# A change to a kernel

A Trainium2 kernel in raw Bass. Each change is traced through the code before it is run; then its result is given, and at the end why.

## The inputs

From the reference program:

~~~python
D_MODEL = 1024
BATCH = 1
SEQ = 512
DEPTH = 2
CTX_LEN = 256
GRID_W = 64
Q_BLOCK = 128
ROPE_THETA = 10000.0
EPS = 1e-6
F_GROUPS = 4
F_GROUP_DIM = 128
F_WIDTH = F_GROUPS * F_GROUP_DIM
MLA_HEADS = 8
MLA_Q_RANK = 256
MLA_KV_RANK = 256
MLA_NOPE_DIM = 64
MLA_ROPE_DIM = 32
MLA_QK_DIM = MLA_NOPE_DIM + MLA_ROPE_DIM
MLA_V_DIM = 64
MLA_WIDTH = MLA_HEADS * MLA_V_DIM
GQA_HEADS = 8
GQA_KV_HEADS = 2
GQA_GROUP = GQA_HEADS // GQA_KV_HEADS
GQA_HEAD_DIM = 64
GQA_WIDTH = GQA_HEADS * GQA_HEAD_DIM
GQA_KV_WIDTH = GQA_KV_HEADS * GQA_HEAD_DIM
N_BRANCHES = 3
D_FF = 4 * D_MODEL
N_MOD = 6
KV_COLS = MLA_KV_RANK + MLA_ROPE_DIM + 2 * GQA_KV_WIDTH
KV_SPLITS = (MLA_KV_RANK, MLA_KV_RANK + MLA_ROPE_DIM, MLA_KV_RANK + MLA_ROPE_DIM + GQA_KV_WIDTH)
REST_SPLITS = (F_WIDTH, F_WIDTH + MLA_Q_RANK, F_WIDTH + MLA_Q_RANK + GQA_WIDTH)
IN_COLS = KV_COLS + F_WIDTH + MLA_Q_RANK + GQA_WIDTH + N_BRANCHES * D_MODEL
HEAD_DIM = 64
N_A_LAYERS = DEPTH // 2
MEM_HEADS = 4
def setup_inputs(seed=0):
    out = dict(first_inputs(seed))
    for name, value in second_inputs(seed + 1).items():
        if name != "x":
            out[name + "_2"] = value
    return out
def setup_inputs(seed=0):
    import zlib
    import numpy as np
    out = dict(_drawn_inputs(seed))
    spreads = {}
    factors = {'ctx': 7.273,
     'b_ada': 4.072,
     'b_gate': 8.0,
     'mla_q_g': 8.0,
     'mla_kv_g': 8.0,
     'w_uq': 6.29,
     'w_uk': 6.879,
     'gqa_q_g': 8.0,
     'gqa_k_g': 8.0,
     'a_norm_2': 3.991,
     'a_q_norm_2': 8.0,
     'a_k_norm_2': 7.757,
     'a_lambda_q1_2': 3.689,
     'a_subln_2': 7.095,
     'kv_norm_2': 8.0,
     'b_norm_2': 8.0,
     'mem_norm_2': 8.0,
     'mem_q_norm_2': 8.0,
     'mem_k_norm_2': 8.0}
    for name, (base, spread) in spreads.items():
        noise = np.random.default_rng([zlib.crc32(name.encode()), seed]).standard_normal(out[name].shape)
        drawn = base * np.exp(spread * noise) if base else spread * noise
        out[name] = __import__('jax').numpy.asarray(drawn.astype(out[name].dtype))
    for name, factor in factors.items():
        out[name] = (out[name] * factor).astype(out[name].dtype)
    return out
~~~

## The kernel

This version passes the check below. Parts that the changes do not touch are left out, as marked.

~~~python
from collections import namedtuple
from contextlib import ExitStack, contextmanager
import itertools
from math import sqrt
import numpy as np
import concourse.bass as bass
from concourse import mybir
F32 = mybir.dt.float32
F32R = mybir.dt.float32r
I32 = mybir.dt.int32
ALU = mybir.AluOpType
ACT = mybir.ActivationFunctionType
AX_X = mybir.AxisListType.X
ds = bass.ds
P = 128
D = 1024
KD = D // P
S, M = 512, 256
T = S + M
XT, CT, NT = S // P, M // P, T // P
DEPTH = 2
EPS = 1e-6
H = 8
NOPE, ROT, QK = 64, 32, 96
HD = 64
# ... lines 26 to 30 left out
GATE_COL = QG_COL + 512
# ... lines 32 to 35 left out
HEADS = 2 * H
# ... lines 37 to 53 left out
        self.sem, self.n = sem, 0
class Chain:
    def __init__(self, sem):
        self.sem, self.base, self.k = sem, 0, 0
    def link(self, eng, ins):
        self.k += 1
        ins.then_inc(self.sem, 1)
        eng.wait_ge(self.sem, self.base + self.k)
# ... lines 62 to 74 left out
def bc(ap, axis, n):
    v = ap.unsqueeze(axis)
    shape = list(v.shape)
    shape[axis] = n
    return v.to_broadcast(shape)
def build(nc, A, out):
    ctx = ExitStack()
    with ctx:
        def sb(name, *shape, dt=F32):
            return ctx.enter_context(nc.sbuf_tensor(name, [P, *shape], dt))
# ... lines 85 to 90 left out
        def signal(name):
            return Signal(ctx.enter_context(nc.semaphore(name)))
# ... lines 93 to 100 left out
        U = placed("U", 34128)
# ... lines 102 to 118 left out
        P1 = view(0, NT, GATE_COL)
# ... lines 120 to 122 left out
        OT = view(at_ot, KD, T)
# ... lines 124 to 134 left out
        ps = ctx.enter_context(nc.psum_tensor("ps", [P, 8, 512], F32))
# ... lines 136 to 183 left out
        st_ready = signal("st_ready")
        p_ready = signal("p_ready")
        p_rounded = signal("p_rounded")
        p_split = signal("p_split")
        pv_done = signal("pv_done")
# ... lines 189 to 192 left out
        row_loaded = signal("row_loaded")
        j_ready = signal("j_ready")
        j_rounded = signal("j_rounded")
        j_split = signal("j_split")
        v_rounded = signal("v_rounded")
# ... lines 198 to 203 stand in the diff
        mac_taken = signal("mac_taken")
        mac_bias = signal("mac_bias")
        mac_stored = signal("mac_stored")
        w_rounded = [signal(f"w_rounded{s}") for s in range(SLOTS)]
        w_split = [signal(f"w_split{s}") for s in range(SLOTS)]
        credited = [mm_done, evac_done, act_done, dve_done, xn_ready, scores_ready, max_ready,
                    probs_ready, probsT_ready, probsT_sbuf, o_ready, o_done]
        dve_chain = Chain(ctx.enter_context(nc.semaphore("dve_chain")))
        act_chain = Chain(ctx.enter_context(nc.semaphore("act_chain")))
        streams = []
        def stream(n, parts, issue):
            streams.append((n, parts, issue))
        def rows(w, k=KD):
            return w.rearrange("(k p) n -> p k n", k=k)
        def slot(s, k, n, at=0):
# ... lines 219 to 223 left out
        def parts(hi_l, lo_l, hi_r, lo_r):
# ... lines 225 to 250 left out
        def gemm(G, mms, evac, depth, split=None, join=True, ready=None, loads=None, macs=None):
            n, parts, issue = streams[at_stream[0]]
            at_stream[0] += 1
            with block(join) as b:
# ... lines 255 to 272 left out
                def _(pe):
                    def body(i):
                        for s in range(SLOTS):
                            pe.wait_ge(ring_full[s].sem, i * (16 * parts) + ring_full[s].n + 16 * parts)
                            for g in range(G):
# ... lines 278 to 282 left out
                                for m, (bank, cols, pairs) in enumerate(mms(s, g, (s * G + g) % depth)):
                                    for k, (lhsT, rhs) in enumerate(pairs):
                                        piece = None
                                        if split and split[3] == 3 and m == k == 0 and g < 3:
                                            piece = g
                                        elif split and split[3] == 4 and g == 0 and k % 6 == 0:
                                            piece = k // 6
                                        if piece is not None:
                                            pe.wait_ge(w_split[s].sem, i * split[3] + (w_split[s].n + piece + 1))
# ... lines 292 to 296 left out
                if split:
                    name, cols, hi, pieces = split
                    one = cst[:, 1:2].to_broadcast([P, cols // pieces])
                    def splitter(eng):
                        def body(i):
                            for s in range(SLOTS):
                                eng.wait_ge(ring_full[s].sem, i * (16 * parts) + ring_full[s].n + 16 * parts)
                                for q in range(pieces):
                                    piece = slice(q * cols // pieces, (q + 1) * cols // pieces)
# ... lines 306 to 311 left out
                                    eng.wait_ge(w_rounded[s].sem, i * pieces + (w_rounded[s].n + q + 1))
# ... lines 313 to 335 left out
        def start():
            with block(False) as b:
                @b.sync
                def _(sp):
# ... lines 340 to 345 left out
                    sp.dma_start(X[:, XT:NT, :], A["ctx"].rearrange("a (t p) d -> p (a t) d", p=P)).then_inc(ctx_loaded.sem, 16)
# ... lines 347 to 356 left out
                def _(pool):
                    for sg in credited:
                        pool.sem_inc(sg.sem, CREDIT)
# ... lines 360 to 413 left out
        class Macs:
# ... lines 415 to 425 left out
            def store(self, sp, u):
                l, part, half = self.units[u]
# ... lines 428 to 431 left out
            def sp(self, sp, slot_index):
# ... lines 433 to 441 left out
                if u is not None:
                    l, part, half = self.units[u]
# ... lines 444 to 451 left out
            def load(self, sp, u, q):
                l, part, half = self.units[u]
# ... lines 454 to 459 left out
            def pieces(self, dve, slot_index, q0, q1):
# ... lines 461 to 495 left out
            def take(self, dve, slot_index):
# ... lines 497 to 499 left out
                l, part, half = self.units[u]
                dve.wait_ge(mac_summed.sem, self.base + u + 1)
                if part % 3 == 2:
                    dve.wait_ge(mac_bias.sem, 32 * (self.row_base + self.rows[u + 1]))
                    dve.tensor_tensor(MAC_ROW[0:2, :], ps[0:2, self.bank, :], MAC_ROW[0:2, :], ALU.add).then_inc(mac_taken.sem, 1)
                else:
                    at = part * KD + half * 4
                    m = modc[:, l, at:at + 4, 0:self.conds]
                    sums = ps[:, self.bank, 0:8].rearrange("p (a b) -> p a b", b=2)[:, :, 0:self.conds]
                    dve.tensor_tensor(m, m, sums, ALU.add).then_inc(mac_taken.sem, 1)
            def all_taken(self, eng):
                eng.wait_ge(mac_taken.sem, self.base + len(self.units))
        def small(l, b):
                @b.sync
                def _(sp):
                    with nc.allow_non_contiguous_dma("columns of small parameters"):
                        for part in range(2):
                            sp.dma_start(bgate[:, part, :], A["b_gate"][l].rearrange("(j p) -> p j", p=P)).then_inc(loaded.sem, 16)
# ... lines 518 to 571 left out
        def place_tile(act, p, l, part, t, bank):
# ... lines 573 to 575 left out
            for k in range(KD):
                last = act.activation(HT[:, k, tokens], ps[:, bank + k // 4, k % 4 * P:(k % 4 + 1) * P], ACT.Identity,
                                      scale=modc[:, l, (part + 1) * KD + k, who:who + 1],
# ... lines 579 to 655 left out
        def fourier(nt):
            parts = [(0, XT, S, 1)] + ([(XT, CT, M, S // M)] if nt > XT else [])
            with block() as b:
# ... lines 659 to 688 left out
                def _(act):
                    g = 0
                    for t0, n, toks, step in parts:
                        for f in range(4):
# ... lines 693 to 695 left out
                            for trig in range(2):
                                g += 1
                                act.wait_ge(mm_done.sem, mm_done.n + g)
                                act.activation(AB[:, trig, 0:toks], ps[:, trig, 0:toks], ACT.Copy,
                                               scale=sqrt(step)).then_inc(evac_done.sem, 1)
# ... lines 701 to 709 left out
        RS = stat[:, 128:128 + 96]
        TMP = view(at_att, 6144)
        def squares(dve, src, sums, width):
            shape = list(src.shape)[1:]
# ... lines 714 to 738 left out
        def prepare_vector(b, nt, nq):
# ... lines 740 to 743 left out
            sums = [(ckv, RS[:, 0:nt], 256), (cq, RS[:, 6:6 + nq], 256),
# ... lines 745 to 769 left out
        def transposes(jobs, stores=()):
            with block() as b:
# ... lines 772 to 781 left out
                def _(act):
                    for n, (srcs, evs) in enumerate(jobs):
                        act.wait_ge(mm_done.sem, mm_done.n + n + 1)
                        if before := sum(a < n and a % 2 == n % 2 for a, _, _ in stores):
                            act.wait_ge(tile_stored[n % 2].sem, tile_stored[n % 2].n + 16 * before)
# ... lines 787 to 793 left out
                def _(sp):
                    for after, dram, sbuf in stores:
                        sp.wait_ge(evac_done.sem, evac_done.n + after + 1)
                        sp.dma_start(dram, sbuf).then_inc(tile_stored[after % 2].sem, 16)
# ... lines 798 to 816 left out
        def up(nt, nq):
            n, parts, issue = streams[at_stream[0]]
# ... lines 819 to 831 left out
            with block() as b:
                @b.tensor
                def _(pe):
                    for s in range(2):
                        pe.wait_ge(ring_full[s].sem, ring_full[s].n + 16 * parts)
# ... lines 837 to 842 left out
                def _(act):
                    for g, (pairs, cols, dst, gain) in enumerate(groups):
# ... lines 845 to 848 left out
                        (act.activation(dst, src, ACT.Copy) if gain is None else
                         act.activation(dst, src, ACT.Copy, scale=gain)).then_inc(evac_done.sem, 1)
# ... lines 851 to 856 left out
                def _(dve):
                    qm = P1[:, 0:nq, F_COL:F_COL + 768].rearrange("p t (h d) -> p t h d", d=QK)
# ... lines 859 to 865 left out
                def _(pool):
                    kr = P1[:, 0:nt, KR_COL:KR_COL + ROT]
                    for h in range(H):
                        last = pool.tensor_copy(KF[:, 0:nt, h, NOPE:QK], kr)
                    last.then_inc(ones_ready.sem, 1)
                    pool.wait_ge(ones_ready.sem, ones_ready.n + 1)
            ones_ready.n += 1
            for s in range(2):
                ring_full[s].n += 16 * parts
            mm_done.n += len(groups)
            evac_done.n += len(groups)
        HB = 3
        PART = KD * 96
        homes = [("X", 0), ("X", 4 * T), ("U", at_ft + 4 * T)]
        QH, QL, KH, KL = [[rounded_view(f"{name}{i}", where, at + n * T, T) for i, (where, at) in enumerate(homes)]
                          for n, name in enumerate(("q_hi", "q_lo", "k_hi", "k_lo"))]
        VA = [rounded_view(f"v_hi{p}", "ring1", p * 1536, NT, P) for p in range(2)]
        VB = [rounded_view(f"v_lo{p}", "ring1", p * 1536 + 768, NT, P) for p in range(2)]
        PF = [ring[1][:, 3072 + i * 512:3072 + (i + 1) * 512] for i in range(HB)]
        PH = [rounded_view(f"p_hi{i}", "U", at_pr + i * 1024, 512) for i in range(HB)]
# ... lines 886 to 900 stand in the diff
            kbuf = lambda h: h % HB if mla(h) else (2, 0)[kv_of(h)]
            new_keys = lambda h: mla(h) or h in (H, H + H // KVH)
            new_values = lambda h: mla(h) or h in (H, H + 1, H + H // KVH, H + H // KVH + 1)
            row = lambda h: QH[h % HB][QK:QK + 1] if mla(h) else QL[h % HB][HD:HD + 1]
            pieces = {h: (["q", "k", "rest"] if new_keys(h) else ["q", "rest"] if ctx else ["q"]) for h in range(HEADS)}
            piece_at = list(itertools.accumulate([0] + [len(pieces[h]) for h in range(HEADS)]))
            values_at = list(itertools.accumulate([0] + [int(new_values(h)) for h in range(HEADS)]))
            maxima = [0, 1, 2, 3] + ([4] if ctx else [])
            MM = len(maxima)
# ... lines 910 to 916 stand in the diff
            def k_cols(h, t):
                c = KG_COL + (0 if mla(h) else kv_of(h) * HD)
                return KF[:, t, h, :] if mla(h) else P1[:, t, c:c + HD]
            def piece_parts(h, i):
                kind = pieces[h][i]
                if kind == "q":
                    return [("q", range(0, XT), 0)]
# ... lines 924 to 936 stand in the diff
                    for h in range(HEADS):
                        past(sp, n_taken, nt_0, h + 1)
                        sp.dma_start(row(h)[:, 0:nq * P].rearrange("a (t q) -> a t q", q=P).bitcast(F32),
                                     NMT[0:nq, :].bitcast(F32)).then_inc(row_loaded.sem, 16)
                        if h == H:
                            past(sp, pv_done, pv_0, H * UH)
                            hi_again(sp)
                @b.tensor
                def _(pe):
                    def piece(h, i):
                        n = piece_at[h] + i
                        past(pe, j_split, js_0, n)
                        for what, tiles, at in piece_parts(h, i):
                            for t in tiles:
                                src = q_cols(h, t) if what == "q" else k_cols(h, t)
                                c = at + t % XT * P
                                last = pe.transpose(ps[0:QK if mla(h) else HD, 4, c:c + P], src, ident[:, :])
                        last.then_inc(j_ready.sem, 1)
                    def maximum(h, m):
                        n = h * MM + m
                        past(pe, j_split, js_0, piece_at[h + 1])
                        past(pe, m_taken, mt_0, n)
                        past(pe, n_taken, nt_0, h)
                        d = QK if mla(h) else HD
                        q, k = QH[h % HB], KH[kbuf(h)]
# ... lines 962 to 966 left out
                        else:
                            for c in range(2):
                                last = pe.matmul(ps[:, c, 0:M], q[0:d, (XT + c) * P:(XT + c + 1) * P], k[0:d, S:T],
                                                 start=True, stop=True)
                        last.then_inc(m_ready.sem, 1)
                    def maxima_turned(h):
                        past(pe, m_taken, mt_0, (h + 1) * MM)
                        pe.transpose(ps[0:nq, 0, 0:P], NM[:, h % 2, 0:nq], ident[:, :]).then_inc(n_ready.sem, 1)
                    def scores(g):
                        h, j = g // UH, g % UH
                        if h >= HEADS:
                            return
                        past(pe, p_ready, p_0, g - 1)
                        if j == 0:
                            pe.wait_ge(row_loaded.sem, row_0 + 16 * (h + 1))
                        qh, ql, kh, kl = QH[h % HB], QL[h % HB], KH[kbuf(h)], KL[kbuf(h)]
                        for i in range(2 if j == 6 else 1):
                            t = XT + i if j == 6 else j
                            q = slice(S, T) if j == 6 else slice(0, S)
                            k = slice(t * P, (t + 1) * P)
                            o = ps[:, 2 + g % 2, i * M:(i + 1) * M] if j == 6 else ps[:, 2 + g % 2, :]
                            if mla(h):
# ... lines 989 to 991 left out
                            for n, (lhsT, rhs) in enumerate(pairs):
                                last = pe.matmul(o, lhsT, rhs, start=(n == 0), stop=(n == len(pairs) - 1))
                        last.then_inc(st_ready.sem, 1)
                    def values(g):
                        h, j = g // UH, g % UH
                        past(pe, p_split, psp_0, g + 1)
                        if j == 0:
                            past(pe, v_split, vs_0, values_at[h + 1])
                            past(pe, o_taken, o_0, h - 1)
                        if j == 6:
                            past(pe, o_taken, o_0, h)
                        va, vb, hi, lo = VA[h % 2], VB[h % 2], PH[g % HB], PL[g % HB]
                        for i in range(2 if j == 6 else 1):
                            t = XT + i if j == 6 else j
                            c = slice(i * M, (i + 1) * M) if j == 6 else slice(0, S)
                            o = ps[:, 7, 0:M] if j == 6 else ps[:, 5 + h % 2, :]
                            for n, (lhsT, rhs) in enumerate(((va, hi), (va, lo), (vb, hi))):
                                last = pe.matmul(o, lhsT[:, t, :], rhs[:, c], start=(n == 0 and t in (0, XT) and t == (XT if j == 6 else 0)),
# ... lines 1010 to 1035 stand in the diff
                        n = piece_at[h] + i
                        act.wait_ge(j_ready.sem, j_0 + n + 1)
                        w = QK if mla(h) else HD
                        for what, tiles, at in piece_parts(h, i):
                            c0, c1 = tiles[0] * P, (tiles[-1] + 1) * P
                            src = ps[0:w, 4, at:at + c1 - c0]
                            dst = QH[h % HB] if what == "q" else KH[kbuf(h)]
                            last = act.activation(dst[0:w, c0:c1], src, ACT.Copy)
                            if not mla(h):
                                again = KL[kbuf(h)][0:HD] if what == "k" else QH[h % HB][HD:P]
# ... lines 1046 to 1069 stand in the diff
                        n = piece_at[h] + i
                        if not mla(h) and pieces[h][i] == "k":
                            past(dve, st_ready, st_0, (h - HB + (0 if h == H else 1)) * UH)
                            dve.tensor_scalar(KL[kbuf(h)][HD:HD + 1, :], cst[HD:HD + 1, 1:2].to_broadcast([1, T]), 1.0, None,
                                              ALU.mult)
                        dve.wait_ge(j_rounded.sem, jr_0 + n + 1)
                        for what, tiles, at in piece_parts(h, i):
                            c0, c1 = tiles[0] * P, (tiles[-1] + 1) * P
                            src = ps[:, 4, at:at + c1 - c0]
                            w = QK if mla(h) else HD
                            hi = QH[h % HB] if what == "q" else KH[kbuf(h)]
                            lo = QL[h % HB][0:w] if what == "q" else KL[kbuf(h)][0:w] if mla(h) else KH[kbuf(h)][HD:P]
                            last = dve.tensor_tensor(lo[:, c0:c1], src[0:w], hi[0:w, c0:c1].bitcast(F32), ALU.subtract)
                        last.then_inc(j_split.sem, 1)
                    def maximum(h, m):
                        dve.wait_ge(m_ready.sem, m_0 + h * MM + m + 1)
                        if m < XT:
                            src = ps[:, 0:2, :].rearrange("p a b -> p (a b)")[:, 0:T]
                            dst = NM[:, h % 2, m:m + 1]
                        else:
                            src, dst = ps[:, 0:2, 0:M], NM[:, h % 2, XT:NT]
                        dve.tensor_reduce(dst, src, AX_X, ALU.max, negate=True).then_inc(m_taken.sem, 1)
                    def maxima_rows(h):
# ... lines 1093 to 1109 stand in the diff
                        ones = slice(HD, P) if p == 0 else slice(0, HD)
                        one = bc(cst[:, 1:2].to_broadcast([P, NT]), 2, HD)
# ... lines 1112 to 1139 stand in the diff
                        pool.tensor_tensor(PL[g % HB][:, :], PF[g % HB], PH[g % HB][:, :].bitcast(F32),
                                           ALU.subtract).then_inc(p_split.sem, 1)
                    def head_values(h):
                        if h >= HEADS or not new_values(h):
                            return
                        n = values_at[h]
                        p = h % 2
                        cols = slice(0, HD) if p == 0 else slice(HD, P)
                        src = VF[:, :, h * HD:(h + 1) * HD] if mla(h) else P1[:, :, VG_COL + kv_of(h) * HD:VG_COL + (kv_of(h) + 1) * HD]
                        past(pool, pv_done, pv_0, (h - 1) * UH)
                        pool.tensor_tensor(VA[p][:, :, cols], src, bc(cst[:, 1:2].to_broadcast([P, NT]), 2, HD),
                                           ALU.mult).then_inc(v_rounded.sem, 1)
                        pool.wait_ge(v_rounded.sem, vr_0 + n + 1)
                        pool.tensor_tensor(VB[p][:, :, cols], src, VA[p][:, :, cols].bitcast(F32),
                                           ALU.subtract).then_inc(v_split.sem, 1)
# ... lines 1155 to 1165 stand in the diff
            for sg in (m_ready, m_taken):
                sg.n += HEADS * MM
            for sg in (n_ready, n_taken, o_taken):
                sg.n += HEADS
            row_loaded.n += 16 * HEADS
            for sg in (j_ready, j_rounded, j_split):
                sg.n += piece_at[HEADS]
# ... lines 1173 to 1178 stand in the diff
        PR = [view(at_att + 4 * T + i * T, T) for i in range(2)]
        PT = [view(at_att + 6 * T + i * T, T) for i in range(2)]
        VS = [view(at_att + 8 * T + i * 384, NT, HD) for i in range(2)]
        NMX, SUM, RSM = stat[:, 224:226], stat[:, 226:228], stat[:, 228:232]
        def over_pairs(n, body):
# ... lines 1184 to 1188 left out
        def attention(heads, dim, units, head0, nkeys, dst, dst_col):
            U1 = len(units)
            UU = 2 * U1
            with block() as b:
# ... lines 1193 to 1208 left out
                def _(pe):
                    def body(i, first, end):
                        def at(sg, k):
                            return i * UU + sg.n + k
                        def scores(u):
                            s, (q, k0, k1) = u // U1 % 2, units[u % U1]
                            if u % U1 == 0:
                                pe.wait_ge(head_loaded[s].sem, i * 48 + head_loaded[s].n + 48 * (1 + u // UU))
                            pe.wait_ge(probs_ready.sem, at(probs_ready, u - 1))
                            for c in range(k0 * P, k1 * P, 512):
                                e = min(c + 512, k1 * P)
                                last = pe.matmul(ps[:, 2 * (u % 2) + (c - k0 * P) // 512, 0:e - c],
                                                 QS[s][0:dim, q * P:(q + 1) * P], KS[s][0:dim, c:e],
                                                 start=True, stop=True)
                            last.then_inc(scores_ready.sem, 1)
# ... lines 1224 to 1231 left out
                        def values(u):
                            s, (q, k0, k1) = u // U1 % 2, units[u % U1]
                            pe.wait_ge(probsT_sbuf.sem, at(probsT_sbuf, u + 1))
                            pe.wait_ge(o_done.sem, at(o_done, u - 1))
                            for t in range(k0, k1):
                                last = pe.matmul(ps[:, 6 + u % 2, 0:HD], PT[u % 2][:, (t - k0) * P:(t - k0 + 1) * P],
                                                 VS[s][:, t, :], start=(t == k0), stop=(t == k1 - 1))
                            last.then_inc(o_ready.sem, 1)
# ... lines 1240 to 1252 left out
                def _(dve):
                    def body(i, first, end):
                        def maximum(u):
                            q, k0, k1 = units[u % U1]
                            n = (k1 - k0) * P
                            dve.wait_ge(scores_ready.sem, i * UU + scores_ready.n + u + 1)
                            src = ps[:, 2 * (u % 2):2 * (u % 2) + 2, :].rearrange("p a b -> p (a b)")[:, 0:n]
                            dve.tensor_reduce(NMX[:, u % 2:u % 2 + 1], src, AX_X, ALU.max,
                                              negate=True).then_inc(max_ready.sem, 1)
# ... lines 1262 to 1269 left out
                        def output(u):
                            s, (q, k0, k1) = u // U1 % 2, units[u % U1]
                            dve.wait_ge(o_ready.sem, i * UU + o_ready.n + u + 1)
                            dve.tensor_scalar(dst[:, q, ds(i * (2 * HD) + (u // UU) * 2 * HD + dst_col + s * HD, HD)],
                                              ps[:, 6 + u % 2, 0:HD], RSM[:, u % 4:u % 4 + 1], None,
                                              ALU.mult).then_inc(o_done.sem, 1)
# ... lines 1276 to 1312 left out
        def x_again(l, nq):
            sp = nc.sync
            if l == 0:
                sp.dma_start(X[:, 0:XT, :], A["x"].rearrange("a (t p) d -> p (a t) d", p=P)).then_inc(x_back.sem, 16)
                sp.dma_start(X[:, XT:NT, :], A["ctx"].rearrange("a (t p) d -> p (a t) d", p=P)).then_inc(x_back.sem, 16)
# ... lines 1318 to 1506 left out
        CH = 4
        CHUNKS = DFF // (CH * P)
# ... lines 1509 to 1522 left out
        def mlp(l, nq, mix, wo_done_at):
# ... lines 1524 to 1527 left out
            rounded, split = w_rounded, w_split
            next_w2, next_w1 = min(3, G // 2), 4
            W1, W2 = 1, 0
            LAST = CHUNKS - 1
# ... lines 1532 to 1534 left out
            def weights(s, tile, n0, n1, w2):
                shape = "p (k n) -> p k n"
# ... lines 1537 to 1540 left out
            with block(False) as b:
                @b.sync
                def _(sp):
# ... lines 1544 to 1560 left out
                    first_loads(sp, lambda s: sp.wait_ge(z_ready.sem, z_ready.n + LAST * Z))
# ... lines 1562 to 1568 left out
                def _(pe):
# ... lines 1570 to 1585 left out
                    def output(z, at, chunks):
                        t, h = z // 2, z % 2
                        pe.wait_ge(z_taken.sem, z_taken.n + at + z - 3)
                        pairs = [pair for c, s in chunks for k in range(CH) for pair in parts(
                            A_HI[c % 2][:, k, t * P:(t + 1) * P], A_LO[c % 2][:, k, t * P:(t + 1) * P],
                            *weights(s, k, h * 512, (h + 1) * 512, True))]
                        for j, (lhsT, rhs) in enumerate(pairs):
                            last = pe.matmul(ps[:, 4 + z % 4, :], lhsT, rhs, start=(j == 0), stop=(j == len(pairs) - 1))
                        last.then_inc(z_ready.sem, 1)
# ... lines 1595 to 1603 left out
                    pe.wait_ge(split[W2].sem, split[W2].n + LAST)
# ... lines 1605 to 1613 left out
                def _(act):
                    def relu(c, g):
                        c0, c1 = halves[g // CH]
                        act.wait_ge(h_ready.sem, h_ready.n + c * G + g + 1)
                        act.wait_ge(a_ready.sem, a_ready.n + c * G + g - 1)
                        act.activation(RELU[:, g % 2, 0:c1 - c0], ps[:, g % 4, 0:c1 - c0], ACT.Relu).then_inc(h_taken.sem, 1)
                    def round_(s, n):
                        act.wait_ge(ring_full[s].sem, ring_full[s].n + 16 * (n + 1))
                        act.activation(W_HI[s][:, :], ring[s][:, 0:WN], ACT.Copy).then_inc(rounded[s].sem, 1)
# ... lines 1623 to 1647 left out
                def _(dve):
# ... lines 1649 to 1656 left out
                    def rest(s, n):
                        dve.wait_ge(rounded[s].sem, rounded[s].n + n + 1)
                        dve.tensor_tensor(W_LO[s], ring[s][:, 0:WN], W_HI[s][:, :].bitcast(F32),
                                          ALU.subtract).then_inc(split[s].sem, 1)
                    def output(at, z):
                        t, h = z // 2, z % 2
                        x = X[:, t, h * 512:(h + 1) * 512]
                        dve.wait_ge(z_ready.sem, z_ready.n + at + z + 1)
                        dve.wait_ge(z_taken.sem, z_taken.n + at + z - 1)
                        dve_chain.link(dve, dve.tensor_tensor(PROD[h], ps[:, 4 + z % 4, :],
                                                              G_ROWS[:, 0 if t < XT else 1, h * 512:(h + 1) * 512], ALU.mult))
                        dve.tensor_tensor(x, x, PROD[h], ALU.add).then_inc(z_taken.sem, 1)
# ... lines 1669 to 1682 left out
                    for t in range(nq):
                        for h in range(2):
                            output((LAST - 1) * Z, 2 * t + h)
                        dve.wait_ge(z_taken.sem, z_taken.n + (LAST - 1) * Z + 2 * t + 2)
# ... lines 1687 to 1792 left out
        def second_start():
# ... lines 1794 to 1798 left out
            with block() as b:
# ... lines 1800 to 1837 left out
                def _(act):
# ... lines 1839 to 1841 left out
                    for i in range(2):
                        act.activation(lam[:, i:i + 1], lam[:, i:i + 1], ACT.Exp).then_inc(act_done.sem, 1)
# ... lines 1844 to 1886 left out
        def head_norms(groups, rotary):
            with block() as b:
                @b.vector
                def _(dve):
                    at, sums = 0, []
# ... lines 1892 to 1968 left out
        def differential():
# ... lines 1970 to 1976 left out
            rec = stat[:, 232:236].rearrange("p (a b) -> p a b", b=2)
            UU = 2 * XT
            w_ready, w_chain = max_ready, dve_chain
            with block() as b:
# ... lines 1981 to 1990 left out
                def _(pe):
                    def body(i, first, end):
                        def scores(u):
                            s, q = (u // XT) % 2, u % XT
                            n = (q + 1) * P
                            if q == 0:
                                pe.wait_ge(head_loaded[s].sem, i * 64 + head_loaded[s].n + 64 * (1 + u // UU))
                            pe.wait_ge(probs_ready.sem, i * UU + probs_ready.n + u - 1)
                            for c in range(2):
                                last = pe.matmul(ps[:, 2 * (u % 2) + c, 0:n], DQ[s][c][0:HD, q * P:(q + 1) * P],
                                                 DK[s][c][0:HD, 0:n], start=True, stop=True)
                            last.then_inc(scores_ready.sem, 1)
# ... lines 2003 to 2010 left out
                        def values(u):
                            s, q = u // XT % 2, u % XT
                            at = i * (4 * HD) + (u // UU) * 4 * HD
                            pe.wait_ge(o_done.sem, i * UU + o_done.n + u - 1)
                            pe.wait_ge(probsT_sbuf.sem, i * UU + probsT_sbuf.n + u + 1)
                            for t in range(q + 1):
                                last = pe.matmul(ps[:, 6 + u % 2, 0:2 * HD], DT[u % 2][:, t * P:(t + 1) * P],
                                                 P2[:, t, ds(at + 2 * DIFF_W + s * 2 * HD, 2 * HD)],
                                                 start=(t == 0), stop=(t == q))
                            last.then_inc(o_ready.sem, 1)
# ... lines 2021 to 2033 left out
                def _(dve):
                    def body(i, first, end):
                        def maximum(u):
                            q = u % XT
                            n = (q + 1) * P
                            dve.wait_ge(scores_ready.sem, i * UU + scores_ready.n + u + 1)
                            diag = ps[:, 2 * (u % 2):2 * (u % 2) + 2, q * P:n]
                            dve_chain.link(dve, dve.tensor_tensor(diag, diag, bc(MASKS[:, 0, :], 1, 2), ALU.add))
                            dve.tensor_reduce(nmx[:, u % 2, :], ps[:, 2 * (u % 2):2 * (u % 2) + 2, 0:n], AX_X, ALU.max,
                                              negate=True).then_inc(max_ready.sem, 1)
# ... lines 2044 to 2060 left out
                        def output(u):
                            s, q = u // XT % 2, u % XT
                            dve.wait_ge(o_ready.sem, i * UU + o_ready.n + u + 1)
                            dve.tensor_copy(O2[:, q, ds(i * (4 * HD) + (u // UU) * 4 * HD + s * 2 * HD, 2 * HD)],
                                            ps[:, 6 + u % 2, 0:2 * HD]).then_inc(o_done.sem, 1)
# ... lines 2066 to 2097 left out
        def stick_breaking():
# ... lines 2099 to 2106 left out
            with block() as b:
# ... lines 2108 to 2118 left out
                        def scores(u):
                            s, q = (u // XT) % 2, u % XT
                            n = (q + 1) * P
                            if q == 0:
                                pe.wait_ge(head_loaded[s].sem, i * 32 + head_loaded[s].n + 32 * (1 + u // UU))
                            pe.wait_ge(dve_done.sem, i * UU + dve_done.n + u - 3)
                            pe.matmul(ps[:, u % 4, 0:n], BQ[s][0:HD, q * P:(q + 1) * P], BK[s][0:HD, 0:n],
                                      start=True, stop=True).then_inc(scores_ready.sem, 1)
# ... lines 2127 to 2133 left out
                        def values(u):
                            s, q = u // XT % 2, u % XT
                            at = i * (2 * HD) + (u // UU) * 2 * HD
                            pe.wait_ge(o_done.sem, i * UU + o_done.n + u - 1)
                            pe.wait_ge(probsT_sbuf.sem, i * UU + probsT_sbuf.n + u + 1)
                            for t in range(q + 1):
                                last = pe.matmul(ps[:, 6 + u % 2, 0:HD], BT[u % 2][:, t * P:(t + 1) * P],
                                                 V2[:, t, ds(at + s * HD, HD)], start=(t == 0), stop=(t == q))
                            last.then_inc(o_ready.sem, 1)
# ... lines 2143 to 2174 left out
                        def output(u):
                            s, q = u // XT % 2, u % XT
                            dve.wait_ge(o_ready.sem, i * UU + o_ready.n + u + 1)
                            dve.tensor_copy(O2[:, q, ds(i * (2 * HD) + (u // UU) * 2 * HD + s * HD, HD)],
                                            ps[:, 6 + u % 2, 0:HD]).then_inc(o_done.sem, 1)
# ... lines 2180 to 2192 left out
                def _(act):
                    act.preload_act_table_set("natural_log_exp_and_others")
                    def body(i, first, end):
                        def softplus(u):
# ... lines 2197 to 2202 left out
                            act.activation(a, a, ACT.Ln, bias=1.0).then_inc(act_done.sem, 1)
                        def probs(u):
# ... lines 2205 to 2207 left out
                            act.activation(BP[k][:, 0:n], BA[u % 4][:, 0:n], ACT.Exp).then_inc(probs_ready.sem, 1)
# ... lines 2209 to 2323 left out
    scale = 1.0 / sqrt(S * P)
# ... lines 2325 to 2348 left out
~~~

## The check

Each version is built for the chip and then run in the instruction-level simulator with its race detector on. The run must end, and the outputs must be finite and agree with the reference within bounds. A version can fail by a data race, a semaphore race, a deadlock, NaN or inf, wrong values, a read of memory that it has not written, or a refusal by the build. The simulator fills memory that was never written with NaN and refuses most reads of bytes that still belong to an earlier tile.

## Change 1, to the kernel above

~~~diff
--- before.py
+++ after.py
@@ -198,6 +198,7 @@
         v_split = signal("v_split")
         o_taken = signal("o_taken")
         ones_ready = signal("ones_ready")
+        r_ready = signal("r_ready")
         mac_loaded = [signal(f"mac_loaded{i}") for i in range(2)]
         mac_freed = signal("mac_freed")
         mac_summed = signal("mac_summed")
@@ -886,15 +887,18 @@
         PL = [rounded_view(f"p_lo{i}", "U", at_pr + i * 1024 + 512, 512) for i in range(HB)]
         NM = view(at_pr + 3072, 2, NT)
         NMT = rounded_view("max_rows", "U", at_pr + 3072 + 16, P)
-        RX = P1[:, 0:2, 0:256]
-        RC = P1[:, 2, 0:256]
+        RX = [P1[:, 2 * i:2 * i + 2, 0:256] for i in range(2)]
+        RC = [P1[:, 4 + i:5 + i, 0:256] for i in range(2)]
+        def in_256(x):
+            return x.rearrange("p (a b) -> p a b", b=256)
         def past(eng, sg, base, n):
             if n > 0:
                 eng.wait_ge(sg.sem, base + n)
         def attend(l, nq):
             ctx = nq == NT
             UH = 7 if ctx else 6
-            AHEAD = 2
+            AHEAD = 3
+            LAST = HEADS * UH
             last_head = HEADS - 1
             mla = lambda h: h < H
             kv_of = lambda h: (h - H) // (H // KVH)
@@ -910,7 +914,7 @@
             st_0, p_0, pr_0, psp_0, pv_0 = st_ready.n, p_ready.n, p_rounded.n, p_split.n, pv_done.n
             m_0, mt_0, n_0, nt_0, row_0 = m_ready.n, m_taken.n, n_ready.n, n_taken.n, row_loaded.n
             j_0, jr_0, js_0, vr_0, vs_0, o_0 = j_ready.n, j_rounded.n, j_split.n, v_rounded.n, v_split.n, o_taken.n
-            one_0 = ones_ready.n
+            one_0, r_0 = ones_ready.n, r_ready.n
             def q_cols(h, t):
                 c, w = (F_COL + h * QK, QK) if mla(h) else (QG_COL + (h - H) * HD, HD)
                 return P1[:, t, c:c + w]
@@ -924,13 +928,16 @@
                 if kind == "k":
                     return [("k", range(0, XT), 0)]
                 return ([("q", range(XT, NT), 0)] if ctx else []) + ([("k", range(XT, NT), 256)] if new_keys(h) else [])
-            def before(h, s):
-                if s >= UH - 2:
-                    return (h + 2, s - UH + 2) if h + 2 < HEADS else None
-                return (h + 1, s + 2) if h + 1 < HEADS and s + 2 < MM else None
-            def after(h, s):
-                return (h + 2, s) if h + 2 < HEADS and s < len(pieces[h + 2]) else None
-            row_slot = MM - 2
+            times = sorted(
+                [((h - 3) * UH + at, 2, "piece", h, i) for h in range(HEADS)
+                 for i, at in zip(range(len(pieces[h])), (UH - 3, UH - 1, UH + 1))] +
+                [((h - 2) * UH + UH - 3 + min(m, 3), 0 if m < 4 else 1, "maximum", h, m) for h in range(HEADS) for m in maxima] +
+                [((h - 1) * UH + 1, 1, "row", h, 0) for h in range(HEADS)])
+            early = [t for t in times if t[0] < 0]
+            def due(g, *kinds):
+                return [t[3:] for t in times if t[0] == g and t[2] in kinds]
+            def on_dve(g):
+                return g % UH in (2, 4, 6)
             with block() as b:
                 @b.sync
                 def _(sp):
@@ -1010,26 +1017,28 @@
                                                  stop=(n == 2 and t == NT - 1))
                         last.then_inc(pv_done.sem, 1)
                     pe.wait_ge(ones_ready.sem, one_0 + 1)
-                    for h in range(2):
-                        for i in range(len(pieces[h])):
+                    for _, _, kind, h, i in early:
+                        if kind == "piece":
                             piece(h, i)
-                        for m in range(MM if h == 0 else 2):
-                            maximum(h, m)
-                        if h == 0:
-                            maxima_turned(0)
+                        elif kind == "maximum":
+                            maximum(h, i)
+                        else:
+                            maxima_turned(h)
                     for g in range(AHEAD):
                         scores(g)
-                    for h in range(HEADS):
-                        for s in range(UH):
-                            g = h * UH + s
-                            if before(h, s):
-                                maximum(*before(h, s))
-                            scores(g + AHEAD)
-                            if s == row_slot and h < last_head:
-                                maxima_turned(h + 1)
-                            if after(h, s):
-                                piece(*after(h, s))
-                            values(g)
+                    for g in range(LAST):
+                        for h, m in due(g, "maximum"):
+                            if m < XT:
+                                maximum(h, m)
+                        scores(g + AHEAD)
+                        for h, m in due(g, "maximum"):
+                            if m == XT:
+                                maximum(h, m)
+                        for h, _ in due(g, "row"):
+                            maxima_turned(h)
+                        for h, i in due(g, "piece"):
+                            piece(h, i)
+                        values(g)
                 @b.scalar
                 def _(act):
                     def piece(h, i):
@@ -1046,24 +1055,39 @@
                                 last = act.activation(again[:, c0:c1], src, ACT.Copy)
                         last.then_inc(j_rounded.sem, 1)
                     def exponentials(g):
-                        if g >= HEADS * UH:
+                        if g >= LAST:
                             return
                         past(act, st_ready, st_0, g + 1)
                         past(act, p_split, psp_0, g + 1 - HB)
                         act.activation(PF[g % HB], ps[:, 2 + g % 2, :], ACT.Exp).then_inc(p_ready.sem, 1)
+                        if on_dve(g):
+                            return
                         past(act, p_ready, p_0, g + 1)
                         past(act, pv_done, pv_0, g + 1 - HB)
                         act.activation(PH[g % HB][:, :], PF[g % HB], ACT.Copy).then_inc(p_rounded.sem, 1)
-                    for h in range(2):
-                        for i in range(len(pieces[h])):
+                    def inverse_sums(h, part):
+                        r = h % 2 * HD
+                        v, ones = slice(r, r + HD), slice(HD - r, P - r)
+                        bank, rec, n = ((5 + h % 2, RX, S), (7, RC, M))[part]
+                        past(act, pv_done, pv_0, h * UH + (6, 7)[part])
+                        past(act, o_taken, o_0, (h - 2) if part == 0 else (h - 1))
+                        sums = in_256(ps[ones, bank, 0:n])
+                        act_chain.link(act, act.activation(rec[h % 2][v], sums, ACT.Ln))
+                        act.activation(rec[h % 2][v], rec[h % 2][v], ACT.Exp, scale=-1.0).then_inc(r_ready.sem, 1)
+                    act.preload_act_table_set("natural_log_exp_and_others")
+                    for _, _, kind, h, i in early:
+                        if kind == "piece":
                             piece(h, i)
                     for g in range(AHEAD):
                         exponentials(g)
-                    for h in range(HEADS):
-                        for s in range(UH):
-                            if after(h, s):
-                                piece(*after(h, s))
-                            exponentials(h * UH + s + AHEAD)
+                    for g in range(LAST):
+                        exponentials(g + AHEAD)
+                        for h, i in due(g, "piece"):
+                            piece(h, i)
+                        if g >= UH and g % UH in (0, 1)[0:1 + ctx]:
+                            inverse_sums(g // UH - 1, g % UH)
+                    for part in range(1 + ctx):
+                        inverse_sums(last_head, part)
                 @b.vector
                 def _(dve):
                     def piece(h, i):
@@ -1093,17 +1117,19 @@
                         dve.wait_ge(n_ready.sem, n_0 + h + 1)
                         dve.wait_ge(row_loaded.sem, row_0 + 16 * h)
                         dve.tensor_copy(NMT[0:nq, :], ps[0:nq, 0, 0:P]).then_inc(n_taken.sem, 1)
+                    def rounded(g):
+                        if g >= LAST or not on_dve(g):
+                            return
+                        past(dve, p_ready, p_0, g + 1)
+                        past(dve, pv_done, pv_0, g + 1 - HB)
+                        dve.tensor_copy(PH[g % HB][:, :], PF[g % HB]).then_inc(p_rounded.sem, 1)
                     def output(h):
-                        j, r = (h if mla(h) else h) // 2, h % 2 * HD
-                        v, ones = slice(r, r + HD), slice(HD - r, P - r)
-                        parts = [(5 + h % 2, RX, 2, 0, S)] + ([(7, RC, 1, S, T)] if ctx else [])
-                        past(dve, pv_done, pv_0, (h + 1) * UH)
-                        for bank, rec, a, c0, c1 in parts:
-                            shape = lambda x: x.rearrange("p (a b) -> p a b", a=2) if a == 2 else x
-                            dve_chain.link(dve, dve.reciprocal(rec[v], shape(ps[ones, bank, 0:c1 - c0])))
-                            last = dve.tensor_tensor(shape(OT[v, j, c0:c1]), shape(ps[v, bank, 0:c1 - c0]), rec[v], ALU.mult)
+                        r = h % 2 * HD
+                        v = slice(r, r + HD)
+                        for part, (bank, rec, c0, c1) in enumerate([(5 + h % 2, RX, 0, S), (7, RC, S, T)][0:1 + ctx]):
+                            past(dve, r_ready, r_0, h * (1 + ctx) + part + 1)
+                            last = dve.tensor_tensor(in_256(OT[v, h // 2, c0:c1]), in_256(ps[v, bank, 0:c1 - c0]), rec[h % 2][v], ALU.mult)
                         last.then_inc(o_taken.sem, 1)
-                        past(dve, o_taken, o_0, h + 1)
                     for i in range(HB):
                         dve.tensor_scalar(KH[i][QK:QK + 1, :], cst[QK:QK + 1, 1:2].to_broadcast([1, T]), 1.0, None, ALU.mult)
                     for p in range(2):
@@ -1112,28 +1138,35 @@
                         dve.tensor_scalar(VA[p][:, :, ones], one, 1.0, None, ALU.mult)
                         last = dve.tensor_scalar(VB[p][:, :, ones], one, 0.0, None, ALU.mult)
                     last.then_inc(ones_ready.sem, 1)
-                    for h in range(2):
-                        for i in range(len(pieces[h])):
+                    for _, _, kind, h, i in early:
+                        if kind == "piece":
                             piece(h, i)
-                        for m in range(MM if h == 0 else 2):
-                            maximum(h, m)
-                        if h == 0:
-                            maxima_rows(0)
-                    for h in range(HEADS):
-                        for s in range(UH):
-                            if before(h, s):
-                                maximum(*before(h, s))
-                            if after(h, s):
-                                piece(*after(h, s))
-                            if s == row_slot and h < last_head:
-                                maxima_rows(h + 1)
-                            if s == UH - 3 and h:
-                                output(h - 1)
+                        elif kind == "maximum":
+                            maximum(h, i)
+                        else:
+                            maxima_rows(h)
+                    for g in range(AHEAD):
+                        rounded(g)
+                    for g in range(LAST):
+                        for h, m in due(g, "maximum"):
+                            if m < XT:
+                                maximum(h, m)
+                        rounded(g + AHEAD)
+                        for h, m in due(g, "maximum"):
+                            if m == XT:
+                                maximum(h, m)
+                        for h, _ in due(g, "row"):
+                            maxima_rows(h)
+                        for h, i in due(g, "piece"):
+                            piece(h, i)
+                        if g >= UH and g % UH == 2:
+                            output(g // UH - 1)
                     output(last_head)
+                    dve.wait_ge(o_taken.sem, o_0 + HEADS)
                 @b.gpsimd
                 def _(pool):
                     def rest(g):
-                        if g >= HEADS * UH:
+                        if g >= LAST:
                             return
                         pool.wait_ge(p_rounded.sem, pr_0 + g + 1)
                         past(pool, pv_done, pv_0, g + 1 - HB)
@@ -1155,11 +1188,10 @@
                     head_values(0)
                     for g in range(AHEAD):
                         rest(g)
-                    for h in range(HEADS):
-                        for s in range(UH):
-                            rest(h * UH + s + AHEAD)
-                            if s == 1:
-                                head_values(h + 1)
+                    for g in range(LAST):
+                        rest(g + AHEAD)
+                        if g % UH == 1:
+                            head_values(g // UH + 1)
             total = HEADS * UH
             for sg in (st_ready, p_ready, p_rounded, p_split, pv_done):
                 sg.n += total
@@ -1173,6 +1205,7 @@
             for sg in (v_rounded, v_split):
                 sg.n += values_at[HEADS]
             ones_ready.n += 1
+            r_ready.n += HEADS * (1 + ctx)
             hi_back.n += 16
         QS = [view(at_att + i * T, T) for i in range(2)]
         KS = [view(at_att + 2 * T + i * T, T) for i in range(2)]
~~~

### Trace

1. The diff, in order.
- New semaphore `r_ready`.
- `RX` and `RC` become pairs: `P1` tiles 0-3 and 4-5, columns 0:256. `in_256` reshapes.
- `AHEAD` goes from 2 to 3; `LAST = HEADS * UH`.
- `times`, `early` and `due` replace `before` and `after`; `on_dve(g)` selects `g % UH in (2, 4, 6)`.
- PE: maxima, rows and pieces follow `due`.
- ACT: `exponentials` skips the rounding for `on_dve` units. New `inverse_sums` uses Ln, then Exp with scale -1, on banks 5, 6 and 7, and increments `r_ready`.
- DVE: new `rounded(g)` writes `PH` and increments `p_rounded`. `output` loses the reciprocal and waits on `r_ready`.
- Pool: same `rest` in a flat loop. The end adds `r_ready.n`.

2. The schedule, with ctx: UH=7, MM=5, HB=3. Pieces of h fall at (h-3)*7 + 4, 6, 8. Maxima of h fall at (h-2)*7 + 4, 5, 6, 7, 7, and row h at (h-1)*7+1. For h=0 the pieces are at -17, -15, -13, the maxima at -10..-7 and the row at -6. Head 1's pieces are at -10, -8, -6 and its maxima at -3, -2, -1, 0, 0. Head 2's pieces are at -3, -1, 1. `maximum(1, 0)` needs `j_split` up to `piece_at[2]`, and the pieces at -6 come earlier. Row h+1 is at 7h+1, and `scores` of head h+1 start at iteration 7h+4. No cycle appears, and every engine takes the items in the same order.

3. Do early pieces overwrite live Q or K? Piece (h,0) at (h-3)*7+4 writes `QH[h % HB]`, last used by head h-3. That head's final scores, unit (h-3)*7+6, are issued at iteration (h-3)*7+3. The PE transpose follows in program order, and matmuls complete in program order on TensorE by the Trainium skill's TensorE page, so `j_ready` covers them. The ones row of `KL` for h=8 waits only `st_ready` 35, yet head 5 also used buffer 2. DVE has already passed `j_rounded` of piece (8,0), issued on PE at iteration 39 after unit 41's scores. That closes it.

4. `RX[h % 2]` reuse: `inverse_sums(h, 0)` waits `o_taken` only to h-2, meaning outputs 0..h-3, while output h-2 read the same half. Is that a write over a live read? The line `past(act, pv_done, pv_0, h * UH + (6, 7)[part])` requires head h's values, and at j==0 these waited `past(pe, o_taken, o_0, h - 1)`, which includes output h-2. Ordered. Part 1 follows `values` j==6, which waits o_taken h.

5. PSUM banks: ACT's Ln reads 5+h%2 after unit 5, and bank 7 after unit 6. DVE reads them after `r_ready` of the same part. PE returns to bank 5+h%2 only at head h+2, after `o_taken` h+1. While ACT reads bank 7, DVE may read bank 5 or 6; different banks. The Ln-to-Exp read-after-write on ACT is covered by `act_chain.link`. Both functions are in the set loaded by `preload_act_table_set`. Whether the `P1` columns 0:256 of tiles 2-5 are dead by then depends on left-out lines; tiles 0-2 were already scratch.

6. Now `p_rounded`. Previously only ACT incremented it, in order of g. Now ACT does `act.activation(PH[g % HB]...).then_inc(p_rounded.sem, 1)` for most units, and DVE does `dve.tensor_copy(PH[g % HB][:, :], PF[g % HB]).then_inc(p_rounded.sem, 1)` for units 2, 4, 6 of each head. Pool waits `pool.wait_ge(p_rounded.sem, pr_0 + g + 1)`, a count. For a DVE unit g the count is right only if ACT's rounding of g+1 cannot finish before DVE's rounding of g. Is that enforced?

7. First such unit, g=2. DVE issues `rounded(2)` in the AHEAD loop. ACT's rounding of 3 waits `pv_done` 1, so `values(0)`. On PE, iteration 0 holds `maximum(1, 3)`, `scores(3)`, `maximum(1, 4)`, then `values(0)`. `maximum(1, 4)` waits `m_taken` 9, which is DVE's take of `maximum(1, 3)`, issued after `rounded(2)`. DVE is a strict FIFO, so the rounding of 3 follows the rounding of 2. Unit 2 closes through the split of m < XT and m == XT.

8. Middle unit, g=4. DVE issues `rounded(4)` at iteration 1, waiting `p_ready` 5 and `pv_done` 2. ACT's unit 5:
- exp waits `st_ready` 6 and `p_split` 3.
- Rounding waits `p_ready` 6 and `pv_done` 3, which is `values(2)`.
Does anything up to PE iteration 2 need DVE work after `rounded(4)`? PE iteration 1 has `maxima_turned(1)`, which waits `m_taken` 10 from DVE iteration 0, and `piece(2, 2)`, which waits `j_split` of the previous piece, an early one. Iteration 2 on PE has only `scores(5)`, waiting ACT's `p_ready` 4, and `values(2)`, waiting `p_split` 3. `p_split` 3 needs `p_rounded` 3 only. ACT's iteration 1 contains `piece(2, 2)`, waiting `j_ready`; no DVE dependence on `rounded(4)` there. `inverse_sums` starts at g>=7, and its `o_taken` waits concern older outputs.

9. So with units 0..3 rounded, `p_rounded` stands at 4. DVE may still be before `rounded(4)` while ACT finishes exp(4), exp(5) and the rounding of 5, which raises it to 5. Pool's `rest(4)` waits for exactly 5 and proceeds, reading `PH[1]` that DVE has not rewritten (it holds unit 1). The same wait can be met by the increment of either engine.

10. Could `rest(4)` have another closing wait? Its other is `past(pool, pv_done, pv_0, g + 1 - HB)`, that is 2; not the rounding. PE's `values(4)` waits `p_split` 5 only, behind that Pool wait. Nothing closes.

11. Other places. The reverse order, ACT unit 5 then DVE unit 6, is safe: `rounded(6)` waits `p_ready` 7, and ACT issues exp(6) after the rounding of 5. Unit 107 in head 15 lacks step 7's protection, since no maxima remain for a head 16. With UH=6, unit 4 of each head lies in the same position as step 8.

12. Weighing. Deadlock, bounds and buffer reuse close. What stays open is the shared counter `p_rounded`, first at unit 4: two engines' unordered increments can meet one wait. In simulated time DVE probably rounds unit 4 before ACT gets through unit 5, so values could well be right; the fault is one of ordering. The semaphore rule breaks at the wait itself, before the dependent `PH` read becomes a data race. The forecast is a semaphore race, with a data race on `PH` as the second reading.

Verdict before the run: it fails with a semaphore race (chance of passing: 10 in 100).

### Result

The version failed with a semaphore race.

~~~text
SemaphoreRace: Activation (I-3960) increments semaphore 145:p_rounded from 5 to 6 and is not ordered after Pool (I-5241)'s wait for it >= 5, which can be met by DVE (I-4759) (incremented it to 5) and also by this update: on hardware the wait may pass after either.
~~~

## Trying a fix

Steps 8 to 10 found this fault. Pool I-5241 is `rest(4)`'s wait for 5 on `p_rounded`, DVE I-4759 is `rounded(4)`, taking it to 5, and Activation I-3960 rounds unit 5, taking it to 6. Each rounding engine needs its own counter.

~~~diff
--- before.py
+++ after.py
@@ -185,4 +185,5 @@
         p_ready = signal("p_ready")
         p_rounded = signal("p_rounded")
+        p_rounded_dve = signal("p_rounded_dve")
         p_split = signal("p_split")
         pv_done = signal("pv_done")
@@ -915,5 +916,5 @@
             m_0, mt_0, n_0, nt_0, row_0 = m_ready.n, m_taken.n, n_ready.n, n_taken.n, row_loaded.n
             j_0, jr_0, js_0, vr_0, vs_0, o_0 = j_ready.n, j_rounded.n, j_split.n, v_rounded.n, v_split.n, o_taken.n
-            one_0, r_0 = ones_ready.n, r_ready.n
+            one_0, r_0, prd_0 = ones_ready.n, r_ready.n, p_rounded_dve.n
             def q_cols(h, t):
                 c, w = (F_COL + h * QK, QK) if mla(h) else (QG_COL + (h - H) * HD, HD)
@@ -1123,5 +1124,5 @@
                         past(dve, p_ready, p_0, g + 1)
                         past(dve, pv_done, pv_0, g + 1 - HB)
-                        dve.tensor_copy(PH[g % HB][:, :], PF[g % HB]).then_inc(p_rounded.sem, 1)
+                        dve.tensor_copy(PH[g % HB][:, :], PF[g % HB]).then_inc(p_rounded_dve.sem, 1)
                     def output(h):
                         r = h % 2 * HD
@@ -1169,5 +1170,6 @@
                         if g >= LAST:
                             return
-                        pool.wait_ge(p_rounded.sem, pr_0 + g + 1)
+                        sg, base = (p_rounded_dve, prd_0) if on_dve(g) else (p_rounded, pr_0)
+                        pool.wait_ge(sg.sem, base + sum(on_dve(u) == on_dve(g) for u in range(g + 1)))
                         past(pool, pv_done, pv_0, g + 1 - HB)
                         pool.tensor_tensor(PL[g % HB][:, :], PF[g % HB], PH[g % HB][:, :].bitcast(F32),
@@ -1194,6 +1196,9 @@
                             head_values(g // UH + 1)
             total = HEADS * UH
-            for sg in (st_ready, p_ready, p_rounded, p_split, pv_done):
+            for sg in (st_ready, p_ready, p_split, pv_done):
                 sg.n += total
+            on_vector = sum(on_dve(g) for g in range(total))
+            p_rounded.n += total - on_vector
+            p_rounded_dve.n += on_vector
             for sg in (m_ready, m_taken):
                 sg.n += HEADS * MM
~~~

Each counter now has one incrementing engine, in unit order, and `rest(g)` waits for that engine's own count up to g. Unit 107 and the layer with UH=6 are covered by the same arithmetic, and the bases advance by matching totals. No wait is added, and what a rounding of unit g waits for does not need `rest(g)`, so no new cycle arises. Remaining risks are one more semaphore against the limit, a left-out user of `p_rounded`, and a hidden fault in the new reciprocals: their scratch or accuracy. Chance of passing: 82 in 100.

The patched version passed the check.

The pass confirms that one counter for each rounding engine cures the fault and fits the semaphore limit. The hidden fault feared in the reciprocals did not show. Pool's waits now name the units they need. No wait is added, but `rest(4)` is now ordered after `rounded(4)`, which the shared count did not ensure. Separate counters are one repair, not the only one: ordering ACT's next increment after DVE's rounding, or after Pool's wait, would also meet the rule. The schedule, the split rounding and the new reciprocals all stay. The patched version was not run on a chip. The counter totals were not tested alone.

## Why change 1 failed

A count identifies a unit only while an uncounted increment is ordered after the wait or after the increments that the wait counted. The message applies this rule to the wait. Before the change ACT alone incremented `p_rounded`, in unit order, which protected the same Pool line.

The code shows that a chip could be harmed: if ACT came first, Pool could subtract a `PH[1]` still holding unit 1, and `values(4)` could follow. How often timing would allow that is not known.

The trace in hindsight. The forecast was right. Steps 6, 8 and 9 decided it, and they hold.

The last sentence of step 7 gives the wrong reason. Unit 2 closes because `maximum(1, 4)`, ahead of `values(0)` on PE, waits for DVE's take of `maximum(1, 3)`, which DVE issues after `rounded(2)` of the AHEAD loop. The split of `m < XT` and `m == XT` is not needed for that.

Step 5 left the `P1` scratch to left-out lines, and step 12's remark on likely timing was a guess. The patched version keeps the `RX` and `RC` pairs, the `times` schedule and `inverse_sums`, so under this check the doubt that step 5 left is settled. Step 11's further unordered units have the same cause and go with the same repair.

To carry over. When a change moves some of a counted stream's increments to a second engine, check for each wait on the total whether the other engine's next increment could meet it first; if that increment is ordered neither after the wait nor after the increments that the wait counts, the count no longer says which unit is finished.
